# A change to a kernel

A Trainium2 kernel in raw Bass. Each change is traced through the code before it is run; then its result is given, and at the end why.

## The inputs

From the reference program:

~~~python
D_MODEL = 1024
BATCH = 1
SEQ = 512
DEPTH = 2
N_MEM = 256
EPS = 1e-6
HEAD_DIM = 128
RET_HEADS = D_MODEL // (2 * HEAD_DIM)
RET_DK = HEAD_DIM
RET_DV = HEAD_DIM
RET_CHUNK = 128
ROPE_BASE = 10000.0
HG_HEADS = D_MODEL // (2 * HEAD_DIM)
HG_DK = HEAD_DIM
HG_DV = HEAD_DIM
HG_CHUNK = 64
F_FLOOR = 1e-6
DSA_HEADS = D_MODEL // HEAD_DIM
DSA_HD = HEAD_DIM
DSA_BRANCHES = ((128, 1), (512, 4), (2048, 16))
DSA_BLOCK = 128
REL_BUCKETS = 32
REL_MAX_DIST = 2048
XA_HEADS = 4
XA_HD = D_MODEL // XA_HEADS
D_FF = ((8 * D_MODEL // 3 + 127) // 128) * 128
CONV_W = 3
N_EVEN = (DEPTH + 1) // 2
N_ODD = DEPTH // 2
EV_SIZES = (RET_HEADS * RET_DK, RET_HEADS * RET_DK, RET_HEADS * RET_DV, RET_HEADS * RET_DV,
            HG_HEADS * HG_DK, HG_HEADS * HG_DK, HG_HEADS * HG_DV, HG_HEADS * HG_DV)
EV_IN = sum(EV_SIZES)
EV_OUT = RET_HEADS * RET_DV + HG_HEADS * HG_DV
OD_IN = 3 * DSA_HEADS * DSA_HD
OD_OUT = DSA_HEADS * DSA_HD
HEAD_DIM_2 = 64
D_ATTN = D_MODEL // 2
def setup_inputs(seed=0):
    out = dict(first_inputs(seed))
    for name, value in second_inputs(seed + 1).items():
        if name != "x":
            out[name + "_2"] = value
    return out
def setup_inputs(seed=0):
    import zlib
    import numpy as np
    out = dict(_drawn_inputs(seed))
    spreads = {}
    factors = {'ev_ret_norm_g': 3.48,
     'ev_hg_norm_g': 3.3,
     'od_q_norm_g': 8.0,
     'od_k_norm_g': 8.0,
     'xa_norm_g': 8.0,
     'xa_mem_norm_g': 6.813,
     'xa_q_norm_g': 8.0,
     'xa_k_norm_g': 8.0,
     'ffn_conv_b': 4.454,
     'q_norm_g_2': 21.444,
     'k_norm_g_2': 8.0,
     'norm_ffn_g_2': 3.242,
     'pool_scale_2': 3.101}
    for name, (base, spread) in spreads.items():
        noise = np.random.default_rng([zlib.crc32(name.encode()), seed]).standard_normal(out[name].shape)
        drawn = base * np.exp(spread * noise) if base else spread * noise
        out[name] = jnp.asarray(drawn.astype(out[name].dtype))
    for name, factor in factors.items():
        out[name] = (out[name] * factor).astype(out[name].dtype)
    return out
~~~

## The kernel

This version passes the check below. Parts that the changes do not touch are left out, as marked.

~~~python
import contextlib
import math
import numpy as np
import concourse.bass as bass
from concourse import mybir
F32 = mybir.dt.float32
F32R = mybir.dt.float32r
I32 = mybir.dt.int32
ALU = mybir.AluOpType
ACT = mybir.ActivationFunctionType
AX = mybir.AxisListType
P = 128
S = 512
M = 256
D = 1024
KT = D // P
ST = S // P
FT = 22
EPS = 1e-6
# ... lines 20 to 42 left out
LAG = 3
# ... lines 44 to 89 left out
        self.base, self.off = 0, 0
# ... lines 91 to 101 left out
        self.eng, self.sem = eng, chain_sem
        self.job = Pos()
        self.unit = Pos()
        self.piece = Pos()
        self.ar = Pos()
        self.sq = Pos()
        self.stat = Pos()
        self.bc = Pos()
# ... lines 110 to 112 left out
        self.row = Pos()
# ... lines 114 to 117 left out
        self.pv = Pos()
# ... lines 119 to 129 left out
        before = {k: (pos.base, pos.off) for k, pos in self.all.items()}
# ... lines 131 to 135 left out
        for k, (base, off) in before.items():
# ... lines 137 to 140 left out
def program(nc, a, out, scratch):
    ctx = contextlib.ExitStack()
    with ctx:
        WS_T = 44
        base = (nc.sbuf_base + 31) // 32 * 32
        ws = ctx.enter_context(nc.sbuf_tensor("ws", [P, WS_T, S], F32))
        assert nc.sbuf_base - base == WS_T * S * 4
        wsr = nc.alloc_sbuf_tensor_at("wsr", [P, WS_T, S], F32R, offset=base)
        def sb(name, shape, dt=F32):
            return ctx.enter_context(nc.sbuf_tensor(name, shape, dt))
        def sem(name):
            return ctx.enter_context(nc.semaphore(name))
# ... lines 153 to 158 left out
        sq = sb("sq", [P, 2, 2, S])
# ... lines 160 to 175 left out
        halves = sb("halves", [P, 2])
        neghalf = sb("neghalf", [P, 1])
        ms = sb("ms", [P, 32])
        rsq = sb("rsq", [P, 32])
        rsb = sb("rsb", [P, 32])
        gqk = sb("gqk", [P, 6])
        lbt = sb("lbt", [P, 24])
        mxt = sb("mxt", [P, 4])
        den = sb("den", [P, 4])
        rden = sb("rden", [P, 4])
        tick = sb("tick", [P, 1])
        fwr = sb("fwr", [P, KT, 8])
        fH = sb("fH", [P, FW], F32R)
        fL = nc.alloc_sbuf_tensor_at("fL", [P, FW], F32R, offset=hmask_at + 4 * P * 4)
        G = ctx.enter_context(nc.psum_tensor("G", [P, 4, S], F32))
        psS = ctx.enter_context(nc.psum_tensor("psS", [P, 2, S], F32))
        psT = ctx.enter_context(nc.psum_tensor("psT", [P, 2, S], F32))
        st = psS[:, 0, 0:64]
# ... lines 194 to 197 left out
        KX, MV, XQ, XP, XPT = 12, 16, 20, 28, 32
        MEMT, MH, ML = (0, 24), (4, 28), (8, 32)
        XOL, XOH = 0, 36
        OQ, OK, OV, OE, OP, OPT = 0, 8, 16, 24, 32, 36
        FQ, FK, FV, FP, CDEC, FNC, FPT, CX, CB, CC, PX_, PINV, PL = 0, 4, 8, 12, 42, 16, 24, 32, 34, 36, 38, 40, 42
        MG, GATE, MGH, MGL = 8, 16, 24, 32
# ... lines 204 to 211 left out
        at = 0
# ... lines 213 to 217 left out
        memt = [flat(at, 4).rearrange("p (k c) -> p k c", c=M) for at in MEMT]
        kx = flat(KX, 4).rearrange("p (k c) -> p k c", c=M)
# ... lines 220 to 234 left out
        job_done, job_free, piece_done = sem("job_done"), sem("job_free"), sem("piece_done")
        act_read = sem("act_read")
        sq_ready, sq_used = sem("sq_ready"), sem("sq_used")
        ms_ready, rs_ready = sem("ms_ready"), sem("rs_ready")
        cols_ready, rb_ready = sem("cols_ready"), sem("rb_ready")
# ... lines 240 to 242 left out
        s_done, mx_ready, p_exp, p_ready = sem("s_done"), sem("mx_ready"), sem("p_exp"), sem("p_ready")
# ... lines 244 to 246 left out
        mem_in, e_in, pinv_in = sem("mem_in"), sem("e_in"), sem("pinv_in")
        consts = sem("consts")
# ... lines 249 to 255 stand in the diff
        rs_done, rp_ready = sem("rs_done"), sem("rp_ready")
        mean_done, xc_ready = sem("mean_done"), sem("xc_ready")
        fw_in, fw_ready, f_act, c_ready = sem("fw_in"), sem("fw_ready"), sem("f_act"), sem("c_ready")
# ... lines 259 to 261 left out
        ln_in, ln_ready, scan_ready = sem("ln_in"), sem("ln_ready"), sem("scan_ready")
# ... lines 263 to 332 left out
        def _(pe):
# ... lines 334 to 374 left out
            def stats(kind, m, ntt=ST, npairs=4, st=st, added=None):
                if m == 0:
                    wait(pe, ms_ready, c.stat.v)
                if added is None:
                    pe.wait_ge(sq_ready, c.sq.v + 1)
                else:
                    pe.wait_ge(pair_ready, added)
                for tt in range(ntt):
                    for t in range(2 if added is None else 1):
                        lhs = sq[:, c.sq.p, t, tt * P:tt * P + P]
                        if kind == "all":
                            mm = pe.matmul(st[:, tt:tt + 1], lhs, ones[:, 0:1],
                                           start=(m == 0 and t == 0 and tt == 0),
                                           stop=(m == npairs - 1 and t == 1), skip_group_check=True)
                        elif kind == "pair":
                            col = m * ntt + tt
                            mm = pe.matmul(st[:, col:col + 1], lhs, ones[:, 0:1], start=(t == 0),
                                           stop=(t == 1 or added is not None))
                        elif kind == "tile":
                            col = (2 * m + t) * ntt + tt
                            mm = pe.matmul(st[:, col:col + 1], lhs, ones[:, 0:1], start=True, stop=True)
                        else:
                            col = ((2 * m + t) * ntt + tt) * 2
                            mm = pe.matmul(st[:, col:col + 2], lhs, halves[:, 0:2], start=True, stop=True)
                mm.then_inc(sq_used, 1)
                c.sq.off += 1
                if m == npairs - 1:
                    c.stat.off += 1
# ... lines 403 to 447 left out
            def first_jobs(spread_out=True, halves_in=False):
                def first(k):
# ... lines 450 to 457 left out
                if halves_in:
                    pe.wait_ge(w0_ready, 1)
                    take_job()
                    end_job(two_tiles(h_op, range(KT), operand=first))
                    c.unit.off += 1
                else:
# ... lines 464 to 476 stand in the diff
                        wait(pe, pt_ready, c.row.v + (r - 1))
                        for kt in range(nk(r)):
                            mm = pe.transpose(psT[:, r % 2, kt * P:kt * P + P], probs(r)[:, kt * P:kt * P + P],
                                              ident[:])
                        mm.then_inc(t_done, 1)
# ... lines 482 to 487 stand in the diff
                        if r % (ST * per_job) == ST * per_job - 1:
                            end_job(mm)
                c.row.off += rows
                c.lay.off += 1
            h_op, a_op = (hH, hL), (aH, aL)
            m_ops = [(mH[l], mL[l]) for l in range(2)]
            od_op = (wsr[:, OQ:OQ + KT, :], wsr[:, OK:OK + KT, :])
# ... lines 495 to 517 left out
            def bias_rows(part):
                if part == 0:
                    pe.wait_ge(b33_in, 32)
                    pe.wait_ge(b33_mask, 1)
                    pe.wait_ge(ms_ready, c.stat.v)
# ... lines 523 to 530 left out
            for l in range(2):
# ... lines 532 to 648 left out
                else:
# ... lines 650 to 709 left out
                    for s_ in range(32 + PV_LAG):
# ... lines 711 to 723 left out
                        if r >= 0:
                            h, qt = r // ST, r % ST
                            pe.wait_ge(pt_ready, c.row.v + (r + 1))
                            if qt == 0:
                                pe.wait_ge(job_free, values + 2 + 2 * (h // 2))
                                if h > 1:
                                    pe.wait_ge(pv_free, c.pv.v + h - 1)
# ... lines 731 to 741 left out
                for j in range(8):
                    if j < 4:
                        plain(m_ops[l], w=M)
# ... lines 745 to 747 left out
                        total()
                    if j == 1:
# ... lines 750 to 762 stand in the diff
                        mm = pe.matmul(psS[:, r % 2, 0:M], ws[:, XQ + 2 * h + t, qt * P:qt * P + P],
                                       kx[:, 2 * h + t, :], start=(t == 0), stop=(t == 1))
                    return mm
                def pv(h, qt):
                    for t in range(2):
                        for kt in range(2):
                            mm = pe.matmul(G[:, c.job.p * 2 + t, qt * P:qt * P + P],
# ... lines 770 to 776 stand in the diff
                first_jobs()
                stats("half", 0, npairs=1)
                pe.wait_ge(fw_ready, c.lay.v - 2)
                take_job()
                for k in range(KT):
                    for n, (w, h) in enumerate(((fH, hH), (fH, hL), (fL, hH))):
                        mm = pe.matmul(G[:, c.job.p * 2, :], w[:, k * 8:k * 8 + P], h[:, k, :],
# ... lines 784 to 933 left out
        def _(act):
            c = Counts(act, act_chain)
            activation = nc.scalar.activation
            def split(done=job_done, count=None):
                g = c.unit
                act.wait_ge(raw_in[g.p], (g.base + (g.off - g.p)) * 8 + 16)
                if count is not None:
                    act.wait_ge(done, count)
                activation(wH[:, g.p, :], raw[:, g.p, :], ACT.Copy).then_inc(wh_ready, 1)
                g.off += 1
            def step(read=None, unit=True):
                act.wait_ge(job_done, c.job.v + 1)
                g = G[:, c.job.p * 2:c.job.p * 2 + 2, :]
                if read:
                    read(g)
                c.job.off += 1
                if unit:
                    split(job_done, c.job.v)
            def square(src, w=S):
                wait(act, sq_used, c.sq.v - 1)
                activation(sq[:, c.sq.p, :, 0:w], src, ACT.Square).then_inc(sq_ready, 1)
                c.sq.off += 1
            def store(dst, func):
                def read(g):
                    activation(dst, g, func).then_inc(act_read, 1)
                    c.ar.off += 1
                return read
# ... lines 961 to 963 left out
                    activation(oH[k], src(k) if src else tn[:, k % 2, 0:w], ACT.Copy).then_inc(nh_ready, 1)
                    c.nrm.off += 1
# ... lines 966 to 972 stand in the diff
                for jj in range(4):
                    if pieces:
                        for n in range(2):
                            act.wait_ge(piece_done, c.piece.v + 1)
                            c.piece.off += 1
                            split(piece_done, c.piece.v)
# ... lines 979 to 988 left out
            def attention(rows, nk, probs, exp, copy, out_h, per_job, between=None):
                n_out = 0
                def out():
                    nonlocal n_out
                    step(store(out_h(n_out), ACT.Copy), unit=False)
                    n_out += 1
                for s_ in range(rows + LAG):
                    if s_ < rows:
                        act.wait_ge(mx_ready, c.row.v + (s_ + 1))
                        exp(s_).then_inc(p_exp, 1)
                    r = s_ - LAG
# ... lines 1000 to 1006 stand in the diff
                        out()
                out()
                c.row.off += rows
                c.lay.off += 1
            def exp_plain(r, p_):
                return activation(p_, p_, ACT.Exp, bias=mxt[:, r % 4:r % 4 + 1], accum_out=den[:, r % 4:r % 4 + 1])
# ... lines 1013 to 1019 left out
            def ffn(l, gain):
                def pair_step(i):
                    act.wait_ge(job_free, c.job.v + 3)
                    if l is not None:
                        for t in range(2):
                            ins = activation(sq[:, 0, t, :], tn[:, t, :], ACT.Identity,
                                             bias=par1[:, l, bass.ds(i * 2 + (P1["cb"][0] + t), 1)],
                                             scale=par1[:, l, bass.ds(i * 2 + (P1["cw"][0] + 2 * FT + t), 1)])
                        ins.then_inc(act_y, 1)
# ... lines 1029 to 1070 left out
            def bias_exps():
# ... lines 1072 to 1078 left out
                act.dma_start(scratch.rearrange("h (p w) -> h p w", w=E_W + 1)[:, :, 0:E_W],
                              bs.unsqueeze(1).to_broadcast([8, P, E_W])).then_inc(bias_out, 16)
# ... lines 1081 to 1083 left out
            for l in range(2):
                if l == 0:
# ... lines 1086 to 1093 left out
                    act.wait_ge(ln_in, 1)
# ... lines 1095 to 1104 left out
                    for h in range(4):
                        activation(ws[:, ZA + h, :], ws[:, CUM + h, :], ACT.Exp)
                        activation(ws[:, ZB + h, :], ws[:, CUM + h, :], ACT.Exp, scale=-1.0).then_inc(he_exp, 1)
# ... lines 1108 to 1110 left out
                    for n in range(24, 32):
                        act.wait_ge(hs_done, n + 1)
                        b, h = psS[:, n % 2, :], n % 4
                        if n < 28:
                            ins = activation(hsx1[:, h], b.rearrange("p (k q) -> p k q", q=P)[:, 0:2, :], ACT.Copy)
# ... lines 1116 to 1121 stand in the diff
                    for m in range(2):
                        c.job.off += 1
                        act.wait_ge(job_free, c.job.v + 2)
                        square(ws[:, OS2 + 2 * m:OS2 + 2 * m + 2, :])
                    heads(h_tiles[4:8])
                else:
# ... lines 1128 to 1133 left out
                    probs = lambda r: ws[:, OP + r % 4, 0:(r % ST + 1) * P]
# ... lines 1135 to 1139 left out
                    def head_out(h):
                        act.wait_ge(pv_done, c.pv.v + h + 1)
                        activation(wsr[:, OQ + h, :], G[:, 1 + 2 * (h % 2), :], ACT.Copy).then_inc(pvh_ready, 1)
                    value_half(0)
                    for s_ in range(32 + LAG):
                        if s_ < 32:
                            act.wait_ge(mx_ready, c.row.v + (s_ + 1))
                            exp_plain(s_, probs(s_)).then_inc(p_exp, 1)
                        r = s_ - LAG
                        if r >= 0:
                            act.wait_ge(t_done, c.row.v + (r + 1))
# ... lines 1151 to 1156 stand in the diff
                            elif s_ == last[3] + 1:
                                value_half(1)
                        if s_ >= 9 and s_ % 4 == 1:
# ... lines 1160 to 1163 left out
                    c.pv.off += 8
                residual(mem=l, begun=l == 1)
                for j in range(8):
                    step((lambda g: square(g[:, :, 0:M], M)) if j < 4 else None)
# ... lines 1168 to 1180 stand in the diff
                act.dma_start(ws[:, PINV:PINV + 2, :], a["pool_inv"].rearrange("p (a b) -> p a b", b=S))\
                    .then_inc(pinv_in, 16)
                act.dma_start(fwr[:], a["units"][bass.ds(l * UNITS_2 + (sum(UNITS_1) + 10), 1)]
                              .rearrange("u p (k c) -> p (u k) c", c=P)[:, 0:KT, 0:8]).then_inc(fw_in, 16)
                step(square)
                step(square)
# ... lines 1187 to 1193 left out
                def half_square(t):
                    act.wait_ge(job_done, c.job.v + 1)
                    if t == 0:
                        wait(act, sq_used, c.sq.v - 1)
                        activation(sq[:, c.sq.p, 0, :], G[:, c.job.p * 2, :], ACT.Square).then_inc(act_read, 1)
                        c.ar.off += 1
                    else:
                        activation(sq[:, c.sq.p, 1, :], G[:, c.job.p * 2, :], ACT.Square).then_inc(sq_ready, 1)
# ... lines 1202 to 1260 left out
                activation(wsr[:, CC:CC + 2, :], ws[:, CX:CX + 2, :], ACT.Copy).then_inc(cvh_ready, 1)
# ... lines 1262 to 1275 left out
        def _(dve):
            c = Counts(dve, dve_chain)
            V = nc.vector
            def split():
                g = c.unit
                dve.wait_ge(wh_ready, g.v + 1)
                V.tensor_tensor(wL[:, g.p, :], raw[:, g.p, :], wH[:, g.p, :].bitcast(F32), ALU.subtract)\
                    .then_inc(wl_ready, 1)
                g.off += 1
            def step(read=None, unit=True, act_too=False):
                dve.wait_ge(job_done, c.job.v + 1)
                if act_too:
                    dve.wait_ge(act_read, c.ar.v + 1)
                    c.ar.off += 1
                g = G[:, c.job.p * 2:c.job.p * 2 + 2, :]
                if read:
                    read(g)
                else:
                    dve.wait_ge(job_free, c.job.v + 2)
                    V.memset(tick[:], 0.0).then_inc(job_free, 1)
                c.job.off += 1
                if unit:
                    split()
            def store(dst, form=lambda g: g, mul=None):
                def read(g):
                    if mul is None:
                        V.tensor_copy(dst, form(g)).then_inc(job_free, 1)
                    else:
                        V.tensor_scalar(dst, form(g), mul, None, ALU.mult).then_inc(job_free, 1)
                return read
            quarters = lambda g: g.rearrange("p a (b c) -> p (a b) c", c=256)
            def squared(m, read):
                def both(g):
                    dve.wait_ge(sq_ready, c.sq.v + (m + 1))
                    read(g)
                return both
            def rstd(pairs, cols, count):
                c.sq.off += pairs
                dve.wait_ge(sq_used, c.sq.v)
                V.tensor_scalar(ms[:, 0:cols], st[:, 0:cols], 1.0 / count, EPS, ALU.mult, ALU.add).then_inc(ms_ready, 1)
                c.stat.off += 1
                dve.wait_ge(rs_ready, c.stat.v)
            def fold(m):
                a_, b_ = (c.sq.off + m) % 2, (c.sq.off + m + 1) % 2
                if m:
                    dve.wait_ge(sq_ready, c.sq.v + m + 1)
                    if m > 1:
                        dve.wait_ge(sq_used, c.sq.v + m - 1)
                    V.tensor_tensor(sq[:, a_], sq[:, a_], sq[:, b_], ALU.add).then_inc(sq_used, 1)
                if m == 3:
                    dve.wait_ge(sq_used, c.sq.v + 3)
                    V.tensor_tensor(sq[:, a_, 0, :], sq[:, a_, 0, :], sq[:, a_, 1, :], ALU.add).then_inc(sum_ready, 1)
# ... lines 1328 to 1332 left out
            def rstd_raw(pairs, dst, dup, count):
                n = 32 // (4 * dup)
                rows = lambda t: t[:, 0:32].rearrange("p (n c) -> p n c", n=n)
# ... lines 1336 to 1359 left out
                def read(g):
                    for tt in range(ST):
                        ins = V.tensor_scalar(dst[:, tt, :], quarters(g)[:, tt, :], rbc[:, tt * dup:tt * dup + 1],
                                              None, ALU.mult)
                    ins.then_inc(job_free, 1)
                return read
            def scaled(dst):
                def read(g):
                    V.tensor_tensor(dst, g, rb_pair, ALU.mult).then_inc(job_free, 1)
                return read
            def columns(first, n=ST):
                wait(dve, rb_ready, c.bc.v - 1)
                V.tensor_copy(wide[:, c.bc.p, 0:n], rsb[:, first:first + n]).then_inc(cols_ready, 1)
                c.bc.off += 1
# ... lines 1374 to 1386 left out
            def half_step(read, unit=False):
                dve.wait_ge(job_done, c.job.v + 1)
                read(G[:, c.job.p * 2, :]).then_inc(job_free, 1)
# ... lines 1390 to 1392 left out
            def residual(pieces=False, mem=None, gain=None, begun=False):
                for jj in range(4):
# ... lines 1395 to 1397 left out
                    def add(g):
# ... lines 1399 to 1411 left out
                    if mem is not None and jj == 0:
                        split()
                        rstd(4, 2, D)
                        columns(0, 2)
                    else:
                        fold(jj)
# ... lines 1418 to 1424 stand in the diff
                    def tail(g):
                        V.tensor_tensor(out_l(n_out), g, out_h(n_out).bitcast(F32), ALU.subtract).then_inc(job_free, 1)
                    step(tail, unit=False, act_too=True)
                    n_out += 1
                for s_ in range(rows + 2):
                    if s_ < rows:
                        dve.wait_ge(s_done, c.row.v + (s_ + 1))
                        row(s_)
                    r = s_ - 1
                    if 0 <= r < rows:
# ... lines 1435 to 1440 stand in the diff
                out()
                c.row.off += rows
                c.lay.off += 1
            def row_max(r, src):
                return V.tensor_reduce(mxt[:, r % 4:r % 4 + 1], src, AX.X, ALU.max, negate=True)
            def ffn(l, gain, before=None):
                def pair_step(i):
                    step(scaled(tn[:]), unit=False)
                    split()
                    if l is not None:
                        dve.wait_ge(act_y, c.hd.v + 1)
                        for tap, lag in ((1, 1), (0, 2)):
                            for t in range(2):
                                w = par1[:, l, bass.ds(i * 2 + (P1["cw"][0] + tap * FT + t), 1)]
                                ins = V.scalar_tensor_tensor(sq[:, 0, t, lag:S], tn[:, t, 0:S - lag], w,
# ... lines 1456 to 1458 left out
                        ins.then_inc(taps_ready, 1)
# ... lines 1460 to 1465 left out
                    split()
                rstd(4, ST, D)
                columns(0)
                spread_rms()
                dve.wait_ge(job_free, c.job.v + 2)
                V.memset(tick[:], 0.0)
                per_chain = 1 if l is not None else 0
                with c.repeat(FT // 2, job=2, unit=2, hd=1, chain=per_chain) as i:
                    pair_step(i)
                if before:
                    before()
# ... lines 1477 to 1487 left out
            def bias_rows(part):
# ... lines 1489 to 1491 left out
                else:
# ... lines 1493 to 1498 left out
                    V.tensor_tensor(bb, bb, bm.unsqueeze(1).to_broadcast([8, 3, E_W]), ALU.subtract).then_inc(bias_sub, 1)
            m4, lb, oml = lbt[:, 12:16], lbt[:, 16:20], lbt[:, 20:24]
            def bounds():
                c.link(V.tensor_tensor(m4, colx("lb", 0, 4), colx("lb", 4, 4), ALU.max))
                c.link(V.tensor_tensor(m4, m4, colx("lb", 8, 4), ALU.max))
                V.tensor_tensor(lbt[:, 0:12].rearrange("p (r h) -> p r h", r=3),
                                colx("lb", 0, 12).rearrange("p (r h) -> p r h", r=3),
                                m4.unsqueeze(1).to_broadcast([P, 3, 4]), ALU.subtract).then_inc(lb_sub, 1)
# ... lines 1507 to 1556 left out
            for l in range(2):
                if l == 0:
                    def rotary(dst):
                        def read(g):
                            p0, p1 = slice(0, 64), slice(64, P)
                            V.tensor_tensor(dst, g, rot_c.unsqueeze(1).to_broadcast([P, 2, S]), ALU.mult)
                            V.tensor_tensor(tn[p0], g[p1], rot_s[p1].unsqueeze(1).to_broadcast([64, 2, S]), ALU.mult)
                            ins = V.tensor_tensor(tn[p1], g[p0], rot_s[p0].unsqueeze(1).to_broadcast([64, 2, S]), ALU.mult)
                            ins.then_inc(job_free, 1)
                            dve.wait_ge(job_free, c.job.v + 3)
                            c.link(V.tensor_tensor(dst, dst, tn[:], ALU.add))
                        return read
                    rb0 = tn[:, 0, :]
                    def by_rb(at):
                        def read(g):
                            V.tensor_tensor(ws[:, at:at + 2, :], g, rb0.unsqueeze(1).to_broadcast([P, 2, S]), ALU.mult)\
                                .then_inc(job_free, 1)
                        return read
                    def forget(jj):
# ... lines 1576 to 1578 left out
                        for t in range(2):
                            h = 2 * jj + t
                            ins = V.tensor_scalar(f2[:, t, :], f2[:, t, :], oml[:, h:h + 1], lb[:, h:h + 1],
# ... lines 1582 to 1585 left out
                    for j in range(12):
# ... lines 1587 to 1600 left out
                            bias_rows(j - 2)
                        if j == 2:
                            bounds()
                        elif j == 3:
                            c.link(V.tensor_copy(rb0, psT[:, 0, :]))
                            bias_sums()
                    V.memset(tick[:], 0.0).then_inc(ln_in, 1)
                    dve.wait_ge(table_in, 16)
                    n_out = 0
                    for s_ in range(17):
                        if s_ < 16:
                            h, jb = s_ // 4, s_ % 4
                            w = S - jb * P
# ... lines 1614 to 1619 left out
                    for h in range(4):
                        dve.wait_ge(mean_done, h + 1)
                        V.scalar_tensor_tensor(ws[:, XC + h, :], psS[:, h % 2, :], -1.0 / P, ws[:, OS + h, :],
                                               ALU.mult, ALU.add).then_inc(xc_ready, 1)
                    def head_norm(src, gain, gate, to=None):
                        rstd(2, 16, P)
                        first = c.bc.off
                        columns(0)
                        for h in range(4):
                            if h < 3:
                                columns(4 * h + 4)
                            dve.wait_ge(rb_ready, c.bc.v - (1 if h < 3 else 0))
# ... lines 1632 to 1639 left out
                    for h in range(4):
                        ins = V.tensor_tensor_scan(ws[:, CUM + h, :], ws[:, RST, :], ws[:, CUM + h, :], 0.0,
                                                   ALU.mult, ALU.add)
                    ins.then_inc(scan_ready, 1)
# ... lines 1644 to 1668 left out
                    for lev in range(7):
                        for h in range(4):
# ... lines 1671 to 1677 left out
                            if lev < 6:
                                b = psS[:, n % 2, :].rearrange("p (k q) -> p k q", q=P)
                                d = ws[:, DD + h, :].rearrange("p (k q) -> p k q", q=P)
                                if lev == 0:
                                    ins = V.tensor_tensor(d, b, hmask[:, 0:1, :].to_broadcast([P, 4, P]), ALU.mult)
                                else:
                                    wait(dve, hm_ready, n - 3)
                                    ins = V.copy_predicated(d, hmask[:, lev:lev + 1, :].bitcast(I32)
                                                            .to_broadcast([P, 4, P]), b)
                                ins.then_inc(hm_ready, 1)
# ... lines 1688 to 1696 left out
                else:
                    rstd(4, ST, D)
                    by_token(1)
                    for j in range(9):
                        if j < 4:
                            step(squared(j, store(ws[:, OK + 2 * j:OK + 2 * j + 2, :])))
                        elif j < 8:
                            if j == 4:
                                rstd_raw(4, rsb, 1, P)
                                first = c.bc.off
# ... lines 1707 to 1711 left out
                        if 5 <= j <= 8:
                            dve.wait_ge(rb_ready, c.bc.v)
                            for h in (2 * j - 10, 2 * j - 9):
                                ins = V.tensor_tensor(ws[:, OK + h, :], ws[:, OK + h, :], psT[:, (first + h) % 2, :], ALU.mult)
                            if j < 8:
                                for h in (2 * j - 8, 2 * j - 7):
                                    columns(4 * h)
                            else:
                                ins.then_inc(keys_ready, 1)
                                rstd_raw(4, rsq, 1, P)
                    dve.wait_ge(keys_ready, 1)
                    dve.wait_ge(job_free, c.job.v + 2)
                    V.memset(tick[:], 0.0).then_inc(kv_ready, 1)
                    dve.wait_ge(e_in, 16)
                    probs = lambda r: ws[:, OP + r % 4, 0:(r % ST + 1) * P]
                    def row(r):
                        h, qt = r // ST, r % ST
                        c.link(V.scalar_tensor_tensor(probs(r), psS[:, r % 2, 0:(qt + 1) * P], rsq[:, r:r + 1],
                                                      ws[:, OE + h, (3 - qt) * P:S], ALU.mult, ALU.add))
                        row_max(r, probs(r)).then_inc(mx_ready, 1)
                    def value_half(j, t):
                        def read(g):
                            for tt in (2 * t, 2 * t + 1):
                                ins = V.tensor_scalar(ov[:, tt, j * 256:j * 256 + 256],
                                                      g[:, (tt % 2) * 256:(tt % 2) * 256 + 256], rbc[:, tt:tt + 1],
                                                      None, ALU.mult)
                            return ins
                        half_step(read, unit=t == 1)
                    def head_out(h):
                        dve.wait_ge(pvh_ready, c.pv.v + h + 1)
# ... lines 1742 to 1744 left out
                    for s_ in range(32 + 2):
# ... lines 1746 to 1749 left out
                        if 0 <= r < 32:
                            dve.wait_ge(p_exp, c.row.v + (r + 1))
# ... lines 1752 to 1770 left out
                def add_pair(j, w):
                    dve.wait_ge(sq_ready, c.sq.v + j + 1)
                    s2 = sq[:, (c.sq.off + j) % 2]
                    V.tensor_tensor(s2[:, 0, 0:w], s2[:, 0, 0:w], s2[:, 1, 0:w], ALU.add).then_inc(pair_ready, 1)
                for j in range(8):
# ... lines 1776 to 1780 left out
                    if j < 4:
                        add_pair(j, M)
                    if 1 <= j <= 4:
                        norm(lambda k: x[:, k, :], lambda k: col1(l, "xa", k), tiles=range(2 * j - 2, 2 * j))
# ... lines 1785 to 1813 stand in the diff
                else:
                    ffn(1, lambda k: col2("mix", k), lambda: second_gains(par2[:, 0:1, :], fb[:, 0:1]))
            with c.repeat(2, chain=CHAIN_2, **LAYER) as l:
                rstd(4, ST, D)
                by_token(2)
                columns(0)
# ... lines 1820 to 1839 left out
                V.tensor_tensor_scan(ws[0:8, CDEC, :], ones[0:8, 0:1].to_broadcast([8, S]), ft(3), 0.0,
                                     ALU.mult, ALU.add).then_inc(c_ready, 1)
                rstd_part_scaled(rsq[:, 0:16])
                dve.wait_ge(rb_ready, c.bc.v)
                V.tensor_tensor(ws[:, FK, :], ws[:, FK, :], psT[:, 0, :], ALU.mult).then_inc(k0_ready, 1)
                column_pairs(8)
                step(tokens(ws[:, FV:FV + 4, 0:256], 2))
                dve.wait_ge(rb_ready, c.bc.v)
                V.tensor_tensor(ws[:, FK + 1, :], ws[:, FK + 1, :], psT[:, 1, :], ALU.mult).then_inc(keys_ready, 1)
                dve.wait_ge(job_free, c.job.v + 2)
                dve.wait_ge(keys_ready, c.lay.v - 1)
                V.memset(tick[:], 0.0).then_inc(kv_ready, 1)
                probs = lambda r: ws[:, FP + r % 4, 0:(fox_row(r)[1] + 1) * P]
                def row(r):
                    h, qt = fox_row(r)
                    n = (qt + 1) * P
                    col = ((h // 2) * 4 + qt) * 2 + h % 2
                    if r in (0, 8):
                        dve.wait_ge(c_in[r // 8], (c.lay.v - 2) * 16)
                    c.link(V.scalar_tensor_tensor(probs(r), psS[:, r % 2, 0:n], rsq[:, col:col + 1],
                                                  ws[:, FNC + h, 0:n], ALU.mult, ALU.add))
                    own = ws[:, FP + r % 4, qt * P:n]
                    c.link(V.tensor_tensor(own, own, causal[:], ALU.add))
                    row_max(r, probs(r)).then_inc(mx_ready, 1)
                def half(read, unit=False):
                    dve.wait_ge(job_done, c.job.v + 1)
                    read(G[:, c.job.p * 2, :]).then_inc(job_free, 1)
# ... lines 1867 to 1879 left out
                def half_values(t):
                    def read(g):
                        for i in range(2):
                            tt = 2 * t + i
                            ins = V.tensor_scalar(ws[:, FV + tt, 256:512], g[:, i * 256:i * 256 + 256],
                                                  rbc[:, tt * 2:tt * 2 + 1], None, ALU.mult)
                        return ins
# ... lines 1887 to 1965 left out
                for tap, lag in ((2, 0), (1, 1), (0, 2)):
                    for t in range(2):
                        w = col2("cw", tap * 2 + t)
                        if lag == 0:
                            ins = V.tensor_scalar(y[:, t, :], z[:, t, :], w, None, ALU.mult)
                        else:
                            ins = V.scalar_tensor_tensor(y[:, t, lag:S], z[:, t, 0:S - lag], w, y[:, t, lag:S],
# ... lines 1973 to 1979 left out
                def branch(unit):
                    for jj in range(4):
                        def gated(g):
# ... lines 1983 to 1988 left out
                            ins = V.tensor_tensor(o, o, sq[:, c.mg.p], ALU.add)
                            ins.then_inc(mg_ready, 1)
# ... lines 1991 to 2000 left out
        def _(pool):
            c = Counts(pool, pool_chain)
            W = nc.gpsimd
            W.memset(ident[:], 0.0).then_inc(pool_chain, 1)
            c.chain.off += 1
            W.memset(ones[:], 1.0).then_inc(consts, 1)
            W.memset(neghalf[:], -0.5).then_inc(consts, 1)
            pool.wait_ge(pool_chain, 1)
# ... lines 2009 to 2017 stand in the diff
                for k in range(len(oH)):
                    pool.wait_ge(nh_ready, c.nrm.v + 1)
                    W.tensor_tensor(oL[k], src(k) if src else tn[:, k % 2, 0:w], oH[k].bitcast(F32), ALU.subtract).then_inc(nl_ready, 1)
# ... lines 2021 to 2033 left out
            def level_sums():
                pool.wait_ge(tn_ready, c.nrm.v + 4)
                pool.wait_ge(t4_ready, 1)
                for i, half in enumerate((8, 16, 32, 64, 128)):
                    if i:
                        pool.wait_ge(tb_ready, i)
                    pair = sums[half // 2].rearrange("p h (n two) -> p h n two", two=2)
                    W.tensor_tensor(sums[half], pair[:, :, :, 0], pair[:, :, :, 1], ALU.mult).then_inc(tb_ready, 1)
            rstd(rsb, ST)
            for l in range(2):
# ... lines 2044 to 2051 left out
                else:
                    rstd(rsb, 32)
                    rstd(rsq, 32)
# ... lines 2055 to 2061 stand in the diff
                    rstd(rsb, ST)
            c.job.off = sum(JOBS_1)
            c.lay.off = 3
            c.sq.off, c.bc.off, c.row.off, c.piece.off = 0, 0, 0, 0
            with c.repeat(2, chain=CHAIN_P, job=JOBS_2, stat=6, hd=FT // 2, lay=1, mg=8, mh=4):
                rstd(rsb, ST)
# ... lines 2068 to 2072 left out
                pool.wait_ge(kv_ready, c.lay.v + 1)
# ... lines 2074 to 2085 left out
                W.tensor_tensor(pb[64:P], pb[64:P], u[64:P], ALU.subtract).then_inc(pd_ready, 1)
# ... lines 2087 to 2131 left out
        both = np.zeros((P, UNIT), np.float32)
# ... lines 2133 to 2167 left out
~~~

## The check

Each version is built for the chip and then run in the instruction-level simulator with its race detector on. The run must end, and the outputs must be finite and agree with the reference within bounds. A version can fail by a data race, a semaphore race, a deadlock, NaN or inf, wrong values, a read of memory that it has not written, or a refusal by the build. The simulator fills memory that was never written with NaN and refuses most reads of bytes that still belong to an earlier tile. The race detector takes semaphore waits and drains, with what follows from them, as order. Queue order serves between TensorE's matmuls and transposes, except in the row-tile case below; on another engine it does not order a compute instruction's write after an earlier compute instruction's read, whatever the distance. It also counts as data races, when nothing orders them, two engines on one PSUM bank and 32-partition quadrant, reads included; two matmuls from different row tiles of one tiling mode into one bank and quadrant; and two Pool instructions in which different Q7 cores both read or both write the same 16 partitions, the cores being counted from each operand's start partition. A wait on an engine's compute instruction covers its earlier compute instructions. Most reads of SBUF or PSUM bytes last written under another tensor's name are refused, padding included.

## Change 1, to the kernel above

~~~diff
--- before.py
+++ after.py
@@ -249,7 +249,7 @@
         dve_chain, act_chain, pool_chain = sem("dve_chain"), sem("act_chain"), sem("pool_chain")
         kv_ready, keys_ready = sem("kv_ready"), sem("keys_ready")
         out_done = sem("out_done")
-        pair_ready = sem("pair_ready")
+        pair_ready, last_ready = sem("pair_ready"), sem("last_ready")
         g_in, half_in, w0_round, w0_ready, rot_in = (sem("g_in"), sem("half_in"), sem("w0_round"), sem("w0_ready"),
                                                      sem("rot_in"))
         b_done, b_read = sem("b_done"), sem("b_read")
@@ -464,13 +464,17 @@
                     plain(h_op, operand=first)
                 c.rw.off += 8
                 plain(h_op, operand=second)
-            def attention(rows, nk, probs, score, pv, per_job, scores_read):
+            def attention(rows, nk, probs, score, pv, per_job, scores_read, l, keys_read):
                 pe.wait_ge(kv_ready, c.lay.v + 1)
-                pe.wait_ge(ms_ready, c.stat.v)
+                pe.wait_ge(ms_ready, keys_read)
                 for s_ in range(rows + PV_LAG):
                     if s_ < rows:
+                        if s_ == 12:
+                            pe.wait_ge(last_ready, l + 1)
                         wait(pe, scores_read, c.row.v + (s_ - 1))
                         score(s_).then_inc(s_done, 1)
+                    if s_ == 1:
+                        stats("pair", 3, st=G[:, c.job.p * 2 + 1, :])
                     r = s_ - LAG
                     if 0 <= r < rows:
                         pe.wait_ge(p_ready, c.row.v + (r + 1))
@@ -482,6 +486,8 @@
                     r = s_ - PV_LAG
                     if r >= 0:
                         pe.wait_ge(pt_ready, c.row.v + (r + 1))
+                        if r == 0:
+                            pe.wait_ge(ms_ready, keys_read + 4)
                         if r % (ST * per_job) == 0:
                             take_job()
                         mm = pv(r // ST, r % ST)
@@ -750,13 +756,14 @@
                         spread()
                     if 1 <= j <= 4:
                         stats("pair", j - 1, ntt=2, added=7 * l + j)
+                keys_read = c.stat.v
                 for j in range(4):
                     plain(h_op, operand=normed if j == 0 else None)
                     spread(w=M)
                     if j:
-                        stats("pair", j - 1, added=7 * l + 4 + j)
+                        stats("pair", j - 1, npairs=j, st=st if j < 3 else G[:, (c.job.off + 1) % 2 * 2, :],
+                              added=7 * l + 4 + j)
                 c.nrm.off += 8
-                stats("pair", 3)
                 def score(r):
                     h, qt = r // ST, r % ST
                     for t in range(2):
@@ -770,7 +777,7 @@
                                            xv[:, kt, h * 256 + t * P:h * 256 + t * P + P],
                                            xpt[:, h % 2, kt, qt * P:qt * P + P], start=(kt == 0), stop=(kt == 1))
                     return mm
-                attention(16, lambda r: 2, lambda r: ws[:, XP + r % 4, 0:M], score, pv, 1, p_exp)
+                attention(16, lambda r: 2, lambda r: ws[:, XP + r % 4, 0:M], score, pv, 1, p_exp, l, keys_read)
                 residual(xo_op, operand=stored(c.job.off))
                 ffn()
             with c.repeat(2, **LAYER):
@@ -966,7 +973,6 @@
             h_tiles = [hH[:, k, :] for k in range(KT)]
             def residual(pieces=False, mem=None, gain=None, begun=False):
                 if mem is not None:
-                    act.dma_start(memt[mem], a["mem"]).then_inc(mem_in, 16)
                     act.wait_ge(mem_in, 16 * (mem + 1))
                     for m in range(4):
                         square(memt[mem][:, 2 * m:2 * m + 2, :], M)
@@ -1000,7 +1006,7 @@
                     if r >= 0:
                         act.wait_ge(t_done, c.row.v + (r + 1))
                         copy(r).then_inc(pt_ready, 1)
-                    if between and s_ == rows - LAG:
+                    if between and s_ == 3:
                         between()
                     h = (s_ - PV_LAG) // ST - 1
                     if (s_ - PV_LAG) % ST == 0 and h >= 0 and h % per_job == per_job - 1:
@@ -1116,6 +1122,7 @@
                         else:
                             ins = activation(ws[:, SX2 + h, :], b, ACT.Copy)
                         ins.then_inc(hc_ready, 1)
+                    act.dma_start(memt[0], a["mem"]).then_inc(mem_in, 16)
                     step()
                     in_place(GG + 2, ACT.Silu)
                     heads(h_tiles[0:4], src=lambda k: ws[:, RO + k, :])
@@ -1151,6 +1158,8 @@
                             copy(r).then_inc(pt_ready, 1)
                         if s_ == 1:
                             value_half(1)
+                        elif s_ == 20:
+                            act.dma_start(memt[1], a["mem"]).then_inc(mem_in, 16)
                         for last in (FILL_V2, FILL_V3):
                             if s_ == last[1] + 1:
                                 value_half(0)
@@ -1168,13 +1177,15 @@
                     if 1 <= j <= 4:
                         heads(h_tiles[2 * j - 2:2 * j])
                 for j in range(4):
-                    step(square)
+                    step(square, unit=j < 3)
+                    if j == 2:
+                        activation(den[:, 0:1], neghalf[:], ACT.Exp)
                 xprobs = lambda r: ws[:, XP + r % 4, 0:M]
                 def exp(r):
                     return activation(xprobs(r), psS[:, r % 2, 0:M], ACT.Exp, bias=mxt[:, r % 4:r % 4 + 1],
                                       scale=rsq[:, r:r + 1], accum_out=den[:, r % 4:r % 4 + 1])
                 attention(16, None, xprobs, exp, copy_rows(xpt, n=2),
-                          lambda m: wsr[:, XOH + 2 * m:XOH + 2 * m + 2, :], 1)
+                          lambda m: wsr[:, XOH + 2 * m:XOH + 2 * m + 2, :], 1, lambda: split(job_done, c.job.v))
                 residual(gain=lambda k: col1(l, "ffn", k))
                 ffn(l, (lambda k: col1(1, "mix", k)) if l == 0 else (lambda k: col2("mix", k)))
             with c.repeat(2, chain=2, **LAYER) as l:
@@ -1418,7 +1429,7 @@
                         split()
                     if mem is not None and jj == 1:
                         norm(lambda k: memt[mem][:, k, :], lambda k: col1(mem, "mem", k), M)
-            def attention(rows, probs, row, out_h, out_l, per_job):
+            def attention(rows, probs, row, out_h, out_l, per_job, between):
                 n_out = 0
                 def out():
                     nonlocal n_out
@@ -1435,6 +1446,7 @@
                         dve.wait_ge(p_exp, c.row.v + (r + 1))
                         c.link(V.reciprocal(rden[:, r % 4:r % 4 + 1], den[:, r % 4:r % 4 + 1]))
                         V.tensor_scalar(probs(r), probs(r), rden[:, r % 4:r % 4 + 1], None, ALU.mult).then_inc(p_ready, 1)
+                    between(s_)
                     h = (s_ - PV_LAG) // ST - 1
                     if (s_ - PV_LAG) % ST == 0 and h >= 0 and h % per_job == per_job - 1:
                         out()
@@ -1785,29 +1797,54 @@
                 rstd(4, 8, 256)
                 first = c.bc.off
                 columns(0, 2)
-                for j in range(4):
-                    if j < 3:
-                        columns(2 * j + 2, 2)
-                    def queries(g):
+                def queries(j):
+                    def read(g):
                         for t in range(2):
                             ins = V.tensor_scalar(ws[:, XQ + 2 * j + t, :], g[:, t, :],
                                                   gqk[:, 1 + 2 * l + t:2 + 2 * l + t], None, ALU.mult)
                         ins.then_inc(job_free, 1)
-                    step(squared(j, queries))
-                    if j < 3:
-                        add_pair(j, S)
-                    dve.wait_ge(rb_ready, c.bc.v - (1 if j < 3 else 0))
-                    ins = V.tensor_tensor(kx[:, 2 * j:2 * j + 2, :], kx[:, 2 * j:2 * j + 2, :],
-                                          psT[:, (first + j) % 2, 0:M].unsqueeze(1).to_broadcast([P, 2, M]), ALU.mult)
+                    return squared(j, read)
+                def key_scale(j):
+                    return V.tensor_tensor(kx[:, 2 * j:2 * j + 2, :], kx[:, 2 * j:2 * j + 2, :],
+                                           psT[:, (first + j) % 2, 0:M].unsqueeze(1).to_broadcast([P, 2, M]), ALU.mult)
+                def query_norm(j):
+                    dve.wait_ge(sq_used, c.sq.v + j + 1)
+                    at = st if j < 2 else G[:, pv_slot * 2 + j - 2, :]
+                    V.tensor_scalar(ms[:, 4 * j:4 * j + 4], at[:, 4 * j:4 * j + 4], 1.0 / 256, EPS, ALU.mult, ALU.add)\
+                        .then_inc(ms_ready, 1)
+                    c.stat.off += 1
+                norms = c.stat.v
+                pv_slot = c.job.p
+                for j in range(3):
+                    columns(2 * j + 2, 2)
+                    step(queries(j))
+                    add_pair(j, S)
+                    dve.wait_ge(rb_ready, c.bc.v - 1)
+                    ins = key_scale(j)
+                    if j:
+                        query_norm(j - 1)
                 ins.then_inc(kv_ready, 1)
-                rstd(4, 16, 256)
                 xprobs = lambda r: ws[:, XP + r % 4, 0:M]
                 def row(r):
+                    if r % 4 == 0:
+                        dve.wait_ge(rs_ready, norms + r // 4 + 1)
                     c.link(row_max(r, psS[:, r % 2, 0:M]))
                     V.tensor_tensor(mxt[:, r % 4:r % 4 + 1], mxt[:, r % 4:r % 4 + 1], rsq[:, r:r + 1], ALU.mult)\
                         .then_inc(mx_ready, 1)
+                def between(s_):
+                    if s_ == 1:
+                        query_norm(2)
+                    elif s_ == 2:
+                        step(queries(3), unit=False)
+                        dve.wait_ge(rb_ready, c.bc.v)
+                        key_scale(3).then_inc(last_ready, 1)
+                    elif s_ == 3:
+                        query_norm(3)
+                    elif s_ == 4:
+                        split()
+                        c.sq.off += 4
                 attention(16, xprobs, row, lambda m: wsr[:, XOH + 2 * m:XOH + 2 * m + 2, :],
-                          lambda m: wsr[:, XOL + 2 * m:XOL + 2 * m + 2, :], 1)
+                          lambda m: wsr[:, XOL + 2 * m:XOL + 2 * m + 2, :], 1, between)
                 residual(gain=lambda k: col1(l, "ffn", k))
                 if l == 0:
                     ffn(0, lambda k: col1(1, "mix", k))
@@ -2009,9 +2046,9 @@
             W.affine_select(out=ident[:], in_=ident[:], compare_op=ALU.not_equal, fill=1.0, base=0,
                             pattern=[[-1, P]], channel_multiplier=1).then_inc(consts, 1)
             pool.wait_ge(consts, 5)
-            def rstd(dst, cols):
+            def rstd(dst, cols, at=0):
                 pool.wait_ge(ms_ready, c.stat.v + 1)
-                W.tensor_tensor(dst[:, 0:cols], ms[:, 0:cols], neghalf[:].to_broadcast([P, cols]), ALU.pow)\
+                W.tensor_tensor(dst[:, at:at + cols], ms[:, at:at + cols], neghalf[:].to_broadcast([P, cols]), ALU.pow)\
                     .then_inc(rs_ready, 1)
                 c.stat.off += 1
             def tails(oH, oL, w=S, src=None):
@@ -2055,7 +2092,8 @@
                 norm(m_h[l], m_l[l], M)
                 norm()
                 rstd(rsb, 8)
-                rstd(rsq, 16)
+                for j in range(4):
+                    rstd(rsq, ST, ST * j)
                 rstd(rsb, ST)
                 ffn()
                 if l == 0:
~~~

### Trace

1. Hunks in order.
- New semaphore `last_ready`.
- PE `attention`: `ms_ready` wait becomes `keys_read`. `last_ready` wait at s_=12, `stats("pair", 3)` at s_=1 into a G bank, `ms_ready >= keys_read + 4` before the first pv.
- PE query loop: statistics 0 and 1 in `st` (psS bank 0), statistic 2 in `G[:, (c.job.off + 1) % 2 * 2, :]`.
- Call site passes `l, keys_read`.
- ACT: `a["mem"]` loads moved earlier, into `memt[0]` and `memt[1]`; `between` at s_=3; last query step without its unit, with a dummy Exp into `den[:, 0:1]`.
- DVE: `attention` gains `between`. Queries are split into three jobs plus one deferred; `query_norm` writes 4 columns of `ms` each time; `kv_ready` comes after three key pairs.
- Pool: `rstd` gains `at`; four calls of 4 columns replace one of 16.

2. Counting `ms_ready`. Let K be PE's `keys_read = c.stat.v`, taken after the key statistics. In `stats`, `if m == npairs - 1: c.stat.off += 1`. With `npairs=j` the calls have (m, npairs) = (0,1), (1,2), (2,3), and the s_=1 call has (3,4), so each adds one and PE ends at K+4. DVE's `query_norm(0..3)` increments `ms_ready` to K+1..K+4. Pool runs four `rstd` calls, `rs_ready` +4, and `row` waits `norms + r // 4 + 1`, giving norms+1 at r=0 and norms+4 at r=12. Columns 4j..4j+3 match on all three engines. The counts balance.

3. Is `st` still protected from score(0)? `st = psS[:, 0, 0:64]`, and score(0) writes `psS[:, 0, 0:M]`, the same bank and quadrants. Readers of `st` are `query_norm(0)` and `query_norm(1)`. PE's waits before score(0) are `kv_ready >= c.lay.v + 1`, `ms_ready >= K` and `wait(pe, scores_read, c.row.v - 1)`. `ms_ready >= K` covers only the keys' norm. It was already required by `stats` at m=0.

4. Does `kv_ready` cover them? DVE's trip j=2 issues, in order: `columns(6, 2)`, `step(queries(2))`, `add_pair(2, S)`, the `rb_ready` wait, `ins = key_scale(2)`, then `query_norm(1)`. After the loop, `ins.then_inc(kv_ready, 1)` attaches to `key_scale(2)`, the instruction before `query_norm(1)`. A wait on it covers `query_norm(0)` from trip j=1 but not `query_norm(1)`.

5. Does any other wait cover `query_norm(1)`? PE's `stats("pair", 2)` waits `pair_ready` at 7l+7, set by `add_pair(2)`, also ahead of `query_norm(1)`. The wait on row c.row.v-1 belongs to the previous attention. The `last_ready` wait and the K+4 wait come after score(0). Before the change the wait was `ms_ready, c.stat.v` with its count taken after the queries' statistic group had been entered, though its exact value is resolved here only as the count at that point. In the new order `query_norm(1)` reads psS bank 0, and the PE write of score(0) into that bank has no edge after it. The Trainium skill's PSUM page says two engines on one bank and quadrant must be semaphore-guarded. This suspicion stands as a race.

6. Slot of statistic 2. `raw_in[g.p]` with `g.off - g.p` times 8 fits p = off % 2. Let query job 0 be at even offset s, so jobs 0..3 take slots 0,1,0,1. In pv and the ffn, the slot is used between `take_job()` and `end_job`, so the offset moves at the end of a job; `plain` itself is left out. After job 3, off = s+4, p = 0. Statistic 2 then goes to `(s + 5) % 2 * 2` = bank 2, the first bank of slot 1. DVE has `pv_slot = c.job.p` = 0 before its queries and reads `G[:, pv_slot * 2 + 0, :]` = bank 0 for j=2. Statistic 3 goes to `c.job.p * 2 + 1` = bank 1, and DVE reads bank 1. Only the third disagrees.

7. Could an odd start reconcile them? With s odd PE writes bank 0 and DVE reads bank 2. The disagreement stays.

8. What does bank 2 hold then? Query job 3's first tile. ACT's `square` for job 3 reads both banks of slot 1 after `job_done` and `sq_used >= c.sq.v - 1`, which means statistics 0 and 1 are done. PE's statistic 2 waits only `pair_ready` from `add_pair(2)`, which depends on square 2. So nothing orders PE's write of bank 2, columns 8..11, against ACT's read of bank 2. That is a second bank conflict, in both directions. DVE's `queries(3)` follows `query_norm(2)`'s `sq_used` wait, so it is ordered after the write, but it would read overwritten columns.

9. Values beyond the race: `query_norm(2)` reads columns 8..11 of bank 0, leftover raw queries of job 2, of either sign. Pool's `pow` with -0.5 on a negative base would give NaN for `rsq[:, 8:12]`. This is consumed only at rows 8..11, later than the accesses in steps 5 and 8.

10. Remaining places. PE's s_=1 statistic waits `sq_ready`, set by ACT's square 3, and DVE reaches `query_norm(3)` at s_=3. PE rows 2 and later need `p_exp`, which needs ACT and DVE rows 0 and 1, available before `between(2)`. Row 12 is the first using head 3, and `last_ready` has been given at s_=2, so no cycle shows. ACT's `split` at s_=3 and DVE's at s_=4 agree in count. The dummy Exp writes `den[:, 0:1]`, whose earlier DVE reader precedes the finished output jobs. The lines ordering the early `memt` loads against earlier users of those slots are partly left out.

11. Weighing. The unordered bank 2 pair (PE statistic 2 against ACT square 3) and the psS bank 0 pair (`query_norm(1)` against score(0)) are met on any schedule by a detector that takes semaphore waits and drains, with what follows from them, as order. The wrong bank read would yield NaN or wrong values afterwards. The forecast is a data race on a PSUM bank, reported in the first layer's memory attention.

Verdict before the run: it fails with a data race (chance of passing: 3 in 100).

### Result

The version failed with a data race.

~~~text
PsumBankConflict: PSUM bank conflict (core 0): PE WRITE(psS) and the earlier DVE READ(psS) both use PSUM bank 4, partitions 0-31, and nothing orders them: the earlier instruction is DVE instruction #317 and engine PE is only synchronized with DVE instructions through #315.
Prior Instruction I-12919 : DVE TensorScalarPtr wait:S[sq_used]>=21 out=[dt.float32@ms_set:[[32, 128], [1, 4]]] in=[dt.float32@psS_set:[[1024, 128], [1, 4]], 0.00390625, 0.000001] op0=AluOpType.mult reverse0=False op1=AluOpType.add reverse1=False apply_transpose=False is_tensor_scalar_addr=False is_scalar_tensor_tensor=False is_tensor_tensor_scan=False negate_second_output=False  update:S[ms_ready]++1
Current Instruction I-2524 :  PE Matmult wait:S[pair_ready]>=6 out=[dt.float32@psS_set+4:[[1024, 128], [1, 1]]] in=[dt.float32@ones_set:[[128, 128], [1, 1]], dt.float32@sq_set+1024:[[2048, 128], [1, 128]]] start_tensor_calc=True stop_tensor_calc=True tile_size=(128, 128) tile_position=(0, 0) 
~~~

## Trying a fix

The message names PE's write of `psS` column 4 (`pair_ready>=6`: `stats("pair", 1)`, layer 0) after DVE #317, `query_norm(0)`, which reads columns 0..3 of `st`, the same bank 4. PE knows DVE only through #315, `add_pair(1)`. `stats` waits on `ms_ready` only at `m == 0`, yet the new `query_norm` calls read between statistics. PE must wait for each preceding norm; at j=3 that also covers `query_norm(1)` before score(0) (steps 3 to 5). Statistic 2 must use pv's slot, `c.job.p * 2` (step 6). The same slip stands in `psT`: `key_scale(3)` at DVE `s_ == 2` follows `p_ready` of row 1, so the transposes of rows 0 and 1 may overwrite its bank. The `last_ready` wait belongs at `s_ == LAG`, before them.

~~~diff
--- before.py
+++ after.py
@@ -470,5 +470,5 @@
                 for s_ in range(rows + PV_LAG):
                     if s_ < rows:
-                        if s_ == 12:
+                        if s_ == LAG:
                             pe.wait_ge(last_ready, l + 1)
                         wait(pe, scores_read, c.row.v + (s_ - 1))
@@ -762,5 +762,6 @@
                     spread(w=M)
                     if j:
-                        stats("pair", j - 1, npairs=j, st=st if j < 3 else G[:, (c.job.off + 1) % 2 * 2, :],
+                        pe.wait_ge(ms_ready, keys_read + j - 1)
+                        stats("pair", j - 1, npairs=j, st=st if j < 3 else G[:, c.job.p * 2, :],
                               added=7 * l + 4 + j)
                 c.nrm.off += 8
~~~

The waits K, K+1 and K+2 need only statistics and jobs that PE issued earlier, so they close no cycle. `add_pair(2)` follows both readers of job 2, whose slot statistic 2 now takes. `last_ready` needs scores 0 to 2, job 3 and its square, all issued before `s_ == LAG`. The left risk is in left-out lines: `plain` likely moves the job offset once, and the early load of `memt[1]` in layer 1 has not yet run under the detector. Chance of passing: 80 in 100.

The patched version failed with a data race.

~~~text
RaceCondition: Single-core race (core 0)
WRITE(den) without proper synchronization with prior op WRITE(den) which is Activation instruction #124, but this WRITE is only synchronized with Activation instructions through #123.
Prior Instruction I-10648 : ACT Activation out=[dt.float32@den_set:[[4, 128], [1, 1]]] in=[dt.float32@neghalf_set:[[1, 128], [1, 1]], 0, 1, 0] func=ActivationFunctionType.Exp 
Current Instruction I-10653 : ACT Activation wait:S[mx_ready]>=1 out=[dt.float32@ws_set+14336:[[22528, 128], [1, 256]], dt.float32@den_set:[[4, 128], [1, 1]]] in=[dt.float32@psS_set:[[1024, 128], [1, 256]], dt.float32@mxt_set:[[4, 128], [1, 1]], dt.float32@rsq_set:[[32, 128], [1, 1]], 0] func=ActivationFunctionType.Exp  update:S[p_exp]++1
~~~

### A second try, on top of the first

The run shows the first fault gone: the bank message no longer appears, and a fault that it hid now shows. The prior op #124 is the dummy `activation(den[:, 0:1], neghalf[:], ACT.Exp)`; the current one is `exp(0)`, whose `accum_out` writes the same `den` column. ACT's queue is not taken as order. `exp(0)` waits `mx_ready>=1`; DVE gives it in `row(0)` after `step(queries(2))`, `add_pair(2)` and the unit split, so ACT is covered only through #123, the split of job 2. The dummy, issued after that split without an increment, is covered by no wait before `exp(0)`. It has to precede an ACT instruction that DVE waits for. Issued before job 2's `square`, it is covered by that square's `sq_ready` increment, and the early Exp stays.

~~~diff
--- before.py
+++ after.py
@@ -1179,7 +1179,7 @@
                         heads(h_tiles[2 * j - 2:2 * j])
                 for j in range(4):
-                    step(square, unit=j < 3)
                     if j == 2:
                         activation(den[:, 0:1], neghalf[:], ACT.Exp)
+                    step(square, unit=j < 3)
                 xprobs = lambda r: ws[:, XP + r % 4, 0:M]
                 def exp(r):
~~~

DVE waits for square 2 in `squared` before `row(0)`, so `mx_ready>=1` now covers the dummy write transitively. No count or wait changes, hence no new deadlock. In layer 1 the dummy moves one step earlier, but the last readers of `den` lie in the previous attention, before the memory norms that ACT likely waits for. The unrun remainder, the deferred query job and the early load of `memt[1]`, carries most of the risk. Chance of passing: 80 in 100.

The patched version passed the check.

The pass shows the patches suffice together for the check. The first was run without the second and failed at the dummy write; its separate edits were not tested apart, and nothing was run on a chip. No run reported the wrong slot of statistic 2 or the `psT` pair. They cure the reported faults. `last_ready` at `s_ == LAG` also holds `score(3)`, where only a transpose needs it. At j=1 the new wait repeats `stats`' own. That `plain` moves the offset once was guessed. "need only statistics and jobs" is false: `key_scale` also needs `spread`'s `rb_ready`. "It has to precede an ACT instruction that DVE waits for" is too strict: an increment on the dummy itself, reached by a wait before `exp(0)`, would order it too.

## Why change 1 failed

The deciding rule is in the check and in the Trainium skill's PSUM page: two engines on one bank and quadrant need a semaphore, even at different columns. Before the change a single `rstd(4, 16, 256)` read `st` after all four statistics, and `score(0)` waited for it.

The second fault has its own rule: outside TensorE, the queue does not order two writes to the same bytes for this detector, so the first write needs a completion that the second one's waits reach, or an explicit drain between the two. No dummy write stood there before the change.

A chip could be harmed by the first: that page measured TensorE writes overlapping VectorE reads giving `PSUM_COLLISION` and wrong reads. Whether these two overlap in time was not run. Whether the second could harm a chip was not run either.

The trace in hindsight. The missing protection of psS bank 0 was found, but on a later pair. Steps 3 to 5 follow `score(0)` against `query_norm(1)`; statistic 1, also a writer of `st`, was never tested against `query_norm(0)`.

Step 11 names only the first layer's memory attention as the place; the report falls in that layer's query loop at j=2, before `attention`, and on neither of its two pairs. Step 5 left the old wait unresolved; it was K+1, after the single `rstd`. Step 1 puts the dummy Exp with the last query step; by `if j == 2` it follows the third.

Step 10 compared the dummy Exp with DVE's earlier reader of `den` and not with ACT's next write in `exp(0)`, which the second run reported. It also did not set `key_scale(3)`'s read of `psT` against the transposes.

Step 6's wrong bank stands: bank 2 written, bank 0 read. The patched version writes it through `G[:, c.job.p * 2, :]`, and its wait at j=3 closes step 5's pair. Step 9's NaN was not run. Steps 6 and 10 rested partly on left-out lines.

To carry over. When one read of a shared PSUM bank is split into several reads between successive matmul groups, check every later TensorE write to that bank, the next group's included, for waits or drains, with what follows from them, that cover the reader, such as a wait on its own increment or on that of a later compute instruction of its engine, directly or through other waits. A wait on an instruction issued just before the reader does not cover it. Give an added dummy write the same test against the next write of its bytes, even on its own engine, TensorE apart.
